# A change to a kernel

A Trainium2 kernel in Tile. Each change is traced through the code before it is run; then its result is given, and at the end why.

## The inputs

From the reference program:

~~~python
D_MODEL = 1024
BATCH = 1
SEQ = 256
DEPTH = 1
N_MEM = 256
NORM_EPS = 1e-6
NEG_INF = -1e30
MIX_WIDTH = D_MODEL
MOBA_WIDTH = MIX_WIDTH // 2
RET_WIDTH = MIX_WIDTH - MOBA_WIDTH
MOBA_HEAD_DIM = 64
MOBA_HEADS = MOBA_WIDTH // MOBA_HEAD_DIM
MOBA_BLOCK = 256
MOBA_TOPK = 3
MOBA_Q_BLOCK = 32
ROPE_THETA = 500000.0
ROPE_DIM = MOBA_HEAD_DIM // 4
RET_HEADS = 4
RET_V_DIM = RET_WIDTH // RET_HEADS
RET_QK_DIM = RET_V_DIM // 2
RET_CHUNK = 128
RET_THETA = 10000.0
CROSS_HEADS = 4
CROSS_HEAD_DIM = D_MODEL // CROSS_HEADS
D_FF = -(-8 * D_MODEL // (3 * 256)) * 256
W_MQ = MOBA_WIDTH
W_MK = MOBA_WIDTH
W_MV = MOBA_WIDTH
W_RQ = RET_HEADS * RET_QK_DIM
W_RK = RET_HEADS * RET_QK_DIM
W_RV = RET_WIDTH
W_RG = RET_WIDTH
IN_PROJ_WIDTH = W_MQ + W_MK + W_MV + W_RQ + W_RK + W_RV + W_RG
kernel_name = "hymba_moba_retnet_sandwich_layer"
_drawn_inputs = setup_inputs
def setup_inputs(seed: int = 0) -> dict:
    key = jax.random.key(seed)
    ks = jax.random.split(key, 16)
    def w(k, shape, fan_in):
        return jax.random.normal(k, shape, jnp.float32) * (fan_in ** -0.5)
    def gain(k):
        return 1.0 + 0.05 * jax.random.normal(k, (DEPTH, D_MODEL), jnp.float32)
    return {
        "x": jax.random.normal(ks[0], (BATCH, SEQ, D_MODEL), jnp.float32),
        "mem": jax.random.normal(ks[1], (BATCH, N_MEM, D_MODEL), jnp.float32),
        "g_pre_mix": gain(ks[2]),
        "w_in": w(ks[3], (DEPTH, D_MODEL, IN_PROJ_WIDTH), D_MODEL),
        "w_out": w(ks[4], (DEPTH, MIX_WIDTH, D_MODEL), MIX_WIDTH),
        "g_post_mix": gain(ks[5]),
        "g_pre_cross": gain(ks[6]),
        "g_mem": gain(ks[7]),
        "w_cq": w(ks[8], (DEPTH, D_MODEL, D_MODEL), D_MODEL),
        "w_ckv": w(ks[9], (DEPTH, D_MODEL, 2 * D_MODEL), D_MODEL),
        "w_co": w(ks[10], (DEPTH, D_MODEL, D_MODEL), D_MODEL),
        "g_post_cross": gain(ks[11]),
        "g_pre_ffn": gain(ks[12]),
        "w_gate_up": w(ks[13], (DEPTH, D_MODEL, 2 * D_FF), D_MODEL),
        "w_down": w(ks[14], (DEPTH, D_FF, D_MODEL), D_FF),
        "g_post_ffn": gain(ks[15]),
    }
def setup_inputs(seed=0):
    import zlib
    import numpy as np
    out = dict(_drawn_inputs(seed))
    spreads = {}
    factors = {}
    for name, (base, spread) in spreads.items():
        noise = np.random.default_rng([zlib.crc32(name.encode()), seed]).standard_normal(out[name].shape)
        drawn = base * np.exp(spread * noise) if base else spread * noise
        out[name] = __import__('jax').numpy.asarray(drawn.astype(out[name].dtype))
    for name, factor in factors.items():
        out[name] = (out[name] * factor).astype(out[name].dtype)
    return out
~~~

## The kernel

This version passes the check below. Parts that the changes do not touch are left out, as marked.

~~~python
from contextlib import ExitStack
import concourse.bass as bass
import concourse.tile as tile
from concourse import mybir
from concourse._compat import with_exitstack
F32 = mybir.dt.float32
F32R = mybir.dt.float32r
BF16 = mybir.dt.bfloat16
AF = mybir.ActivationFunctionType
ALU = mybir.AluOpType
AX = mybir.AxisListType
P = 128
D = 1024
EPS = 1e-6
MOBA_HEADS = 8
RET_HEADS = 4
CROSS_HEADS = 4
RING = 9
RAW = 6
FFN_Q = 64
HOMES = {1: ('kT', 'ret', 'qv', '21'), 2: ('qv', 'kT', 'ret', '21'), 3: ('qv', 'kT', 'ret', '21'), 4: ('kT', 'qv', 'ret', '12')}
SEVEN = tuple(HOMES)
ON_CHIP = (3, 4, 2, 1)
HOME_LOADS = "late-pool"
USE = 'r20 r21 d0 1:1 d1 1:2 1:5 d2 1:6 1:3 d3 1:7 d20 1:4 2:1 d21 2:2 d4 2:5 2:6 2:3 2:7 d5 2:4 3:1 3:2 d7 d9 d6 d8 3:5 3:6 3:3 3:7 d10 3:4 d11 d12 d13 d14 4:1 4:5 4:2 4:6 4:3 4:7 d15 4:4'.split()
SPLIT = 'r20 r21 d0 1:1 1:2 d1 1:5 d2 1:3 1:6 d3 1:7 1:4 d20 2:1 2:2 d4 d21 2:5 2:3 2:6 2:4 2:7 d5 3:2 3:1 d7 d6 d9 d8 3:5 3:3 3:6 3:4 3:7 d10 d12 d11 d14 d13 4:1 4:2 4:5 4:6 4:3 d15 4:7 4:4'.split()
DOWN_END = (16, 17, 18, 19)
FIRST_OUT = (0, 512, 768, 1024)
LAST_OUT = (0, 768, 1024)
ROW_TILES = tuple(int(what[1:]) for what in USE if what[0] == "r")
ROWS_AT = FFN_Q + 8
SEVEN_AT = ROWS_AT + 2 * len(ROW_TILES)
DOWN_AT = SEVEN_AT + 8 * len(SEVEN)
WAIT = {
    "cpb0": 2, "cpb1": 1, "cpv0": 7, "cpv1": 1, "cu0": 3, "cu1": 4, "ex_c0": 2, "ex_c1": 1, "ex_m00": 0,
    "ex_m10": 0, "ex_m11": 5, "f0_0": 8, "f0_1": 5, "g_add": 1, "g_silu": 5, "gate0": 3, "gate1": 6,
    "gp1": 5, "gp2": 0, "k_add": 0, "k_hl": 3, "lag": 2, "ret": 9, "low": 6, "mq": 0, "mb": 0, "mrow": 4, "ms": 21, "mst": 5,
    "nm_c0": 6, "nm_c1": 7, "nm_m00": 5, "nm_m10": 5, "nm_m11": 5, "pace": 58, "pv1": 2, "q_hl": 1, "ro0": 7,
    "ro1": 8, "rope_k0": 4, "rope_k1": 10, "rope_q0": 5, "rope_q1": 8, "rope_r0": 4, "rope_r1": 9, "rs": 0,
    "sc_c0": 0, "sc_c1": 0, "u0": 4, "u1": 3, "u2": 2, "u_add": 4, "u_mul": 4, "u_hl": 4, "xa_cross0": 0, "xa_cross1": 1,
    "xa_mix0": 8, "xa_mix1": 4, "near": 18, "now": 5, "sum": 3, "ts": 2, "ts0": 1, "ts1": 3, "s_silu": 4, "s_t0": 4, "s_mul": 1, "s_t1": 1, "xd": 4, "xh_cross0": 1, "xh_cross1": 1, "xh_mix0": 2, "xh_mix1": 2, "xn0": 2, "xn1": 2, "hold0": 1, "hold": 2, "hold_low": 3,
    "xs": 11, "fg0": 4, "fg1": 0, "xw_cross0": 4, "xw_cross1": 3, "xw_mix0": 4, "xw_mix1": 0,
}
WARM = 9
EARLY = 4
C_ID, C_MASK, C_MCOS, C_MSIN, C_RCOS, C_RSIN, C_DEC, C_END = 0, 128, 384, 416, 448, 576, 704, 1728
@with_exitstack
def tile_hybrid_layer(
    ctx: ExitStack,
    tc: tile.TileContext,
    gx: bass.AP,
    memT: bass.AP,
    x: bass.AP,
    mem: bass.AP,
# ... lines 55 to 58 left out
):
    nc = tc.nc
    ctx.enter_context(tc.manual_schedule())
    cpool = ctx.enter_context(tc.tile_pool(name="cpool", bufs=1))
    hlp = ctx.enter_context(tc.tile_pool(name="hlp", bufs=RING))
    rawp = ctx.enter_context(tc.tile_pool(name="rawp", bufs=RAW))
    stp = ctx.enter_context(tc.tile_pool(name="stp", bufs=1))
    t2k = ctx.enter_context(tc.tile_pool(name="t2k", bufs=7))
    p4 = ctx.enter_context(tc.tile_pool(name="p4", bufs=2))
    pt4 = ctx.enter_context(tc.tile_pool(name="pt4", bufs=3))
    actp = ctx.enter_context(tc.tile_pool(name="actp", bufs=1))
    sm = ctx.enter_context(tc.tile_pool(name="sm", bufs=12))
    psS = ctx.enter_context(tc.tile_pool(name="psS", bufs=1, space=bass.MemoryType.PSUM))
    psB = ctx.enter_context(tc.tile_pool(name="psB", bufs=3, space=bass.MemoryType.PSUM))
    psC = ctx.enter_context(tc.tile_pool(name="psC", bufs=1, space=bass.MemoryType.PSUM))
    def tok(t):
        return slice(t * P, (t + 1) * P)
    def tmp2k(name):
        return t2k.tile([P, 512], F32, tag="t2k", name=name)
    def small(name):
        return sm.tile([P, 8], F32, tag="sm", name=name)
    turn = [0]
    def accS(name, slot=None):
        if slot is None:
            slot = turn[0]
            turn[0] = (slot + 1) % 4
        return psS.tile([P, 512], F32, tag=f"S{slot}", name=name)
    def accB(name):
        return psB.tile([P, 512], F32, tag="B", name=name)
    def accC(name):
        return psC.tile([P, 4, P], F32, tag="C", name=name)
    cst = cpool.tile([P, C_DEC], F32, tag="cst", name="cst")
    xg = cpool.tile([P, 288], F32, tag="xg", name="xg")
    gp = xg[:, 0:32].rearrange("p (g k) -> p g k", g=4)
    x_sb = cpool.tile([P, 2, D], F32, tag="x", name="x_sb")
    junk = cpool.tile([P, D], BF16, tag="junk", name="junk")
    mhalf = cpool.tile([P, 8], F32, tag="mhalf", name="mhalf")
    ident = cst[:, C_ID:C_ID + P]
    mcos = cst[:, C_MCOS:C_MCOS + 32].rearrange("p (t d) -> p t d", t=2)
    msin = cst[:, C_MSIN:C_MSIN + 32].rearrange("p (t d) -> p t d", t=2)
    rcos = cst[:, C_RCOS:C_RCOS + 128].rearrange("p (t d) -> p t d", t=2)
    rsin = cst[:, C_RSIN:C_RSIN + 128].rearrange("p (t d) -> p t d", t=2)
    T = {}
    rstd = {}
    emitted = set()
    def need(*keys):
        missing = [k for k in keys if k not in emitted]
        assert not missing, missing
    def st_tile(name, tag):
        T[f"{name}_k"] = stp.tile([P, 8, 512], F32R, tag=tag, name=name)
        T[name] = T[f"{name}_k"].rearrange("p k (s m) -> p s k m", s=2)
    raws, hls = {}, {}
    items = [("w", q) for q in range(FFN_Q)]
    queue = []
    sums = {}
    def load_home(engine, g, home, part, w):
        if part == 0:
            sums[(g, home)] = actp.tile([P, 2, D], F32, tag=home, name=f"sum_{home}{g}")
        engine.dma_start(sums[(g, home)][:, part, :], weights[w])
    def load_weight():
        if not queue:
            return
        q = queue.pop(0)
        kind, w = items[q][:2]
        if kind == "w":
            raws[q] = rawp.tile([P, D], F32, tag="raw", name=f"raw{q}")
            nc.sync.dma_start(raws[q], weights[w])
        else:
            for key in firsts[q]:
                if key[:2] not in follows:
                    load_home(nc.sync, *key)
            load_weight()
    homes = {}
    ringed = []
    split_at = {}
    ret_kept = [1000, 1000]
    beside = {}
    firsts, follows, released = {}, {}, {}
    def free_home(q, i):
        if len(ringed) < RING or last_use[ringed[-RING]] + WAIT["lag"] <= i:
            return "hl"
        if q >= FFN_Q and ("oT", 7, 1) in emitted:
            for tag in ("qv", "kT", "ret") if q < FFN_Q + 8 else ("ret",) if not ret_kept[0] - WAIT["ret"] < q <= ret_kept[1] else ():
                if tag not in homes or last_use[homes[tag]] + WAIT["lag"] <= i:
                    return tag
        return None
    def split_weight(q, parts=1, home="hl"):
        kind = items[q][0]
        if kind == "w":
            raw = raws.pop(q)
        else:
            g, tag, part = items[q][2:5]
            raw = sums[(g, tag)][:, part, :]
        if home == "hl":
            ringed.append(q)
            h = hlp.tile([P, 2, D], F32R, tag="hl", name=f"hl{q}")
        else:
            homes[home] = q
            h = actp.tile([P, 2, D], F32R, tag=home, name=f"hl{q}")
        w = D // parts
        for i in range(parts):
            n = slice(i * w, (i + 1) * w)
            nc.scalar.activation(h[:, 0, n], raw[:, n], AF.Copy)
            nc.vector.tensor_tensor(out=h[:, 1, n], in0=raw[:, n], in1=h[:, 0, n].bitcast(F32), op=ALU.subtract)
        hls[q] = h
        split_at[q] = step_no[0]
        if kind != "w":
            plus, more = items[q][5:7]
            if plus is not None:
                nc.vector.tensor_tensor(out=raw, in0=raw, in1=sums[(g, plus)][:, part, :], op=ALU.add)
            if more is not None:
                nc.gpsimd.dma_start(raw, weights[more], accum_op=ALU.add)
            for key in released.get(q, ()):
                load_home(nc.gpsimd if HOME_LOADS == "late-pool" else nc.sync, *key)
        if kind == "w":
            load_weight()
    def inv_rms(key, ss0, ss1=None, n=1):
        v = small(f"v_{key}")
        if ss1 is None:
            nc.vector.tensor_scalar(v[:, :n], ss0, EPS, None, op0=ALU.add)
        else:
            nc.vector.tensor_scalar(v[:, :n], ss0, ss1, EPS, op0=ALU.add, op1=ALU.add)
        r = cpool.tile([P, 8], F32, tag=f"r_{key}", name=f"r_{key}")
        nc.gpsimd.tensor_tensor(out=r[:, :n], in0=v[:, :n], in1=mhalf[:, :n], op=ALU.pow)
        rstd[key] = r
        return r
    def mean_square(dst, src, n):
        nc.scalar.activation(junk[:, :n], src, AF.Square, scale=1.0 / 32.0, accum_out=dst)
    def gain_split(name, g, src, k):
        dst, cols = T[name], slice(0, 256)
        emitted.update(((name, k, 0), (name, k, 1)))
        nc.scalar.activation(dst[:, 0, k, cols], src, AF.Copy, scale=gp[:, g, k:k + 1])
        nc.vector.scalar_tensor_tensor(dst[:, 1, k, cols], src, gp[:, g, k:k + 1], dst[:, 0, k, cols].bitcast(F32),
                                       op0=ALU.mult, op1=ALU.subtract)
    def split4(name, k0, t, c, n=4):
        dst = T[name][:, 0] if name == "fT" else T[name]
        nc.scalar.activation(dst[:, 0, k0:k0 + n, tok(t)], c[:, :n, :], AF.Copy)
        nc.vector.tensor_tensor(out=dst[:, 1, k0:k0 + n, tok(t)], in0=c[:, :n, :],
                                in1=dst[:, 0, k0:k0 + n, tok(t)].bitcast(F32), op=ALU.subtract)
        emitted.update((name, k, t) for k in range(k0, k0 + n))
    def evac(dst, acc, r):
        nc.scalar.activation(dst, acc, AF.Copy, scale=r)
    def row_rms(key):
        T[f"R_{key}"] = cpool.tile([P, 256], F32, tag="R", name=f"R_{key}")
        c = accC(f"c_R_{key}")
        for t in range(2):
            nc.tensor.transpose(c[:, t, :], rstd[f"{key}{t}"][:, 0:1].to_broadcast([P, P]), ident)
        nc.scalar.activation(T[f"R_{key}"], c[:, 0:2, :].rearrange("p t k -> p (t k)"), AF.Copy)
    active = []
    step_no = [0]
    resumed = [0]
    def spawn(gen, wait=0):
        active.append([step_no[0] + wait, gen])
    def run_side():
        for item in list(active):
            while item[0] <= step_no[0]:
                resumed[0] += 1
                try:
                    item[0] = step_no[0] + next(item[1])
                except StopIteration:
                    active.remove(item)
                    break
# ... lines 221 to 240 left out
    def softmax_unit(key, n, keys, scale, fill, row=None, finish=None, after=None):
# ... lines 242 to 248 left out
        p = p4.tile([P, D], F32, tag="p4", name=f"p_{key}")
# ... lines 250 to 269 left out
        if finish is None:
            pt = pt4.tile([P, 8, P], F32, tag="pt4", name=f"ptT_{key}")
# ... lines 272 to 283 left out
    def masked_banks(t, g):
        keys = P * (t + 1)
        mask = cst[:, C_MASK + 256 - keys:C_MASK + 256]
        T[f"s_m{t}{g}"] = [accS(f"s_m{t}{g}{e}", e) for e in range(2)]
        wide = mask[:, None, :].to_broadcast([P, 512 // keys, keys])
        one, two = [s.rearrange("p (h k) -> p h k", k=keys) for s in T[f"s_m{t}{g}"]]
        nc.scalar.activation(one, wide, AF.Copy)
        nc.vector.tensor_copy(two, wide)
        yield 0
    def moba_unit(t, g, after=None):
# ... lines 294 to 310 left out
    def moba_units():
        yield from moba_unit(0, 0, masked_banks(1, 0))
        yield WAIT["u1"]
        yield from moba_unit(1, 0, masked_banks(1, 1))
        yield WAIT["u2"]
        yield from moba_unit(1, 1)
# ... lines 317 to 389 left out
        on = tmp2k(f"on{t}")
# ... lines 391 to 395 left out
    def ret_gate(t, acc):
        sg = tmp2k(f"rsg{t}")
        nc.scalar.activation(sg, acc, AF.Silu, scale=rstd[f"x{t}"][:, 0:1])
        on = T[f"ron{t}"]
        nc.vector.tensor_tensor(out=on, in0=on, in1=sg, op=ALU.mult)
        yield WAIT[f"gate{t}"]
        c = accC(f"c_ro{t}")
        for j in range(4):
            nc.tensor.transpose(c[:, j, :], on[:, j * P:(j + 1) * P], ident)
        split4("mixT", 4, t, c)
    posts = {}
    def load_gpost(i, wait=0):
        if wait:
            yield wait
        g = cpool.tile([P, D], F32, tag="gpost", name=f"gpost{i}")
        nc.sync.dma_start(g, gpost[i:i + 1, :].to_broadcast([P, D]))
        T["gpost"] = g
        yield 0
    def post_half(stage, t, half, acc):
        key = f"{stage}{t}"
        if key not in posts:
            posts[key] = (small(f"ss_{key}"), [None, None])
        ss, cg = posts[key]
        mean_square(ss[:, half:half + 1], acc, 512)
        cg[half] = tmp2k(f"cg_{key}{half}")
        nc.vector.tensor_tensor(out=cg[half], in0=acc, in1=T["gpost"][:, half * 512:(half + 1) * 512], op=ALU.mult)
    def post_add(stage, t):
        ss, cg = posts.pop(f"{stage}{t}")
        r = inv_rms(f"p_{stage}{t}", ss[:, 0:1], ss[:, 1:2])
        for half in range(2):
            xs = x_sb[:, t, half * 512:(half + 1) * 512]
            nc.vector.scalar_tensor_tensor(xs, cg[half], r[:, 0:1], xs, op0=ALU.mult, op1=ALU.add)
    def post_and_pre(stage, t, g, dst_name, key):
# ... lines 429 to 436 left out
        if stage == "cross":
            src = p4.tile([P, D], F32, tag="p4", name=f"xn{t}")
# ... lines 439 to 457 left out
    def tri(dst, a, b, start, stop):
        nc.tensor.matmul(dst, a[0], b[0], start=start, stop=False, skip_group_check=True)
        nc.tensor.matmul(dst, a[0], b[1], start=False, stop=False, skip_group_check=True)
        nc.tensor.matmul(dst, a[1], b[0], start=False, stop=stop, skip_group_check=True)
    def hi_lo(hi, lo, src):
        nc.scalar.activation(hi, src, AF.Copy)
        nc.vector.tensor_tensor(out=lo, in0=src, in1=hi.bitcast(F32), op=ALU.subtract)
    def half_tiles(name):
        return [pt4.tile([P, 4, 256], F32R, tag="pt4", name=f"{name}{i}") for i in range(2)]
    def cross_unit(t):
        def fill(s):
            qh, ql, kh, kl = T["cqh"], T["cql"], T["ckh"], T["ckl"]
            for h in range(4):
                for kk in range(2):
                    k = 2 * h + kk
                    tri(s[h // 2][:, (h % 2) * 256:(h % 2 + 1) * 256],
                        (qh[:, k, tok(t)], ql[k // 4][:, k % 4, tok(t)]), (kh[:, k, :], kl[:, k, :]), kk == 0, kk == 1)
                if h == 1:
                    yield WAIT[f"sc_c{t}"]
            emitted.add(f"cs{t}")
        def finish(b, src):
            if "pth" not in T:
                need("cs0", "cs1")
                T["pth"] = actp.tile([P, 8, 256], F32R, tag="ret", name="pth")
                T["ptl"] = half_tiles("ptl")
            hi_lo(T["pth"][:, 4 * b:4 * b + 4, tok(t)], T["ptl"][b][:, :, tok(t)], src)
            emitted.add(f"pc{t}{b}")
        return softmax_unit(f"c{t}", 4, 256, 0.0625, fill, rstd[f"x1{t}"], finish)
    def cross_pv(hp):
        need(f"pc0{hp}", f"pc1{hp}")
        for pair in range(2):
# ... lines 489 to 491 left out
            for i in range(2):
                n = slice((k0 + i) * P, (k0 + i + 1) * P)
                for mb in range(2):
                    tri(a[:, i, :], (T["cvh"][:, mb, n], T["cvl"][:, mb, n]),
                        (T["pth"][:, 2 * h + mb, :], T["ptl"][hp][:, 2 * pair + mb, :]), mb == 0, mb == 1)
            hi_lo(T["oT"][:, 0, k0:k0 + 2, :], T["oT"][:, 1, k0:k0 + 2, :], a)
            emitted.update(("oT", k0 + i, t) for i in range(2) for t in range(2))
            if pair == 0:
                yield WAIT[f"cpb{hp}"]
    def ffn_up(t, acc):
        f = tmp2k(f"f0_{t}")
        nc.vector.tensor_tensor(out=f, in0=acc, in1=T[f"sg0_{t}"], op=ALU.mult)
        yield WAIT[f"f0_{t}"]
        c = accC(f"c_f0_{t}")
        for i in range(4):
            nc.tensor.transpose(c[:, i, :], f[:, i * P:(i + 1) * P], ident)
        split4("fT", 0, t, c)
    def ffn_gate(t, acc):
        sg = tmp2k(f"sg0_{t}")
        nc.scalar.activation(sg, acc, AF.Silu)
        T[f"sg0_{t}"] = sg
        yield 0
    def ffn_gate_T(i, acc):
        buf = tmp2k(f"sg{i}")
        T[f"sg{i}"] = buf
        sg = buf[:, 0:256]
        nc.scalar.activation(sg, acc[:, 256:512], AF.Copy)
        yield WAIT["g_add"]
        nc.vector.tensor_tensor(out=sg, in0=acc[:, 0:256], in1=sg, op=ALU.add)
        yield WAIT["g_silu"]
        nc.scalar.activation(sg, sg, AF.Silu)
        emitted.add(f"sg{i}")
    def ffn_up_T(i, acc):
        buf = T.pop(f"sg{i}")
        f = buf[:, 256:512]
        nc.scalar.activation(f, acc[:, 256:512], AF.Copy)
        yield WAIT["u_add"]
        nc.vector.tensor_tensor(out=f, in0=acc[:, 0:256], in1=f, op=ALU.add)
        yield WAIT["u_mul"]
        need(f"sg{i}")
        nc.vector.tensor_tensor(out=f, in0=f, in1=buf[:, 0:256], op=ALU.mult)
        yield WAIT["u_hl"]
        if i == 20:
            T["f5"] = p4.tile([P, 2, 2, 256], F32R, tag="p4", name="f5")
        dst = T["f5"] if i >= 20 else T["fT"][:, (i // 4) % 2]
        hi_lo(dst[:, 0, i % 4, :], dst[:, 1, i % 4, :], f)
        emitted.update(("fT", i, t) for t in range(2))
        if i < 20:
            emitted.difference_update(("fT", i - 8, t) for t in range(2))
    def token_sums():
        T["comb"] = [(pt4 if i < 3 else p4).tile([P, 2, 4, P], F32R, tag="pt4" if i < 3 else "p4", name=f"comb{i}")
# ... lines 543 to 548 left out
            nc.vector.tensor_tensor(out=pair, in0=T["x2T"][:, 0, ks, :].bitcast(F32), in1=T["x2T"][:, 1, ks, :].bitcast(F32),
                                    op=ALU.add)
# ... lines 551 to 560 left out
    def token_operand(m, i):
        plain_k = {1: (2 * i, 0), 2: (2 * i + 1, 0), 4: (2 * i + 1, 1)}
        if m in plain_k:
            k, t = plain_k[m]
            return T["x2T"][:, 0, k, tok(t)], T["x2T"][:, 1, k, tok(t)]
        need(f"comb{i}")
        c = {7: 0, 5: 1, 6: 2, 3: 3}[m]
        return T["comb"][i][:, 0, c, :], T["comb"][i][:, 1, c, :]
    def f_store(g, t, f):
        c = accC(f"c_f{g}_{t}")
        for i in range(4):
            nc.tensor.transpose(c[:, i, :], f[:, i * P:(i + 1) * P], ident)
        dst = T["fT"][:, g % 2]
        nc.scalar.activation(dst[:, 0, :, tok(t)], c, AF.Copy)
        nc.vector.tensor_tensor(out=dst[:, 1, :, tok(t)], in0=c, in1=dst[:, 0, :, tok(t)].bitcast(F32), op=ALU.subtract)
        emitted.update(("fT", 4 * g + i, t) for i in range(4))
        emitted.difference_update(("fT", 4 * g - 8 + i, t) for i in range(4))
    parts = {}
    def seven_done(g, m, acc):
        if m in (1, 5, 6):
            parts[(g, m)] = tmp2k(f"s{m}_{g}")
            nc.scalar.activation(parts[(g, m)], acc, AF.Copy)
        elif m == 2:
            f = parts[(g, 1)]
            nc.vector.tensor_tensor(out=f, in0=acc, in1=f, op=ALU.add)
            yield WAIT["s_silu"]
            nc.scalar.activation(f, f, AF.Silu)
            emitted.add(("silu", g))
        elif m == 3:
            need(("silu", g))
            f = parts[(g, 6)]
            nc.vector.tensor_tensor(out=f, in0=acc, in1=f, op=ALU.subtract)
            nc.vector.tensor_tensor(out=f, in0=f, in1=parts[(g, 1)], op=ALU.mult)
            yield WAIT["s_t0"]
            f_store(g, 0, f)
        elif m == 7:
            nc.vector.tensor_tensor(out=parts[(g, 5)], in0=parts[(g, 5)], in1=acc, op=ALU.subtract)
        else:
            sg = tmp2k(f"sg1_{g}")
            nc.scalar.activation(sg, acc, AF.Silu)
            yield WAIT["s_mul"]
            nc.vector.tensor_tensor(out=sg, in0=parts[(g, 5)], in1=sg, op=ALU.mult)
            yield WAIT["s_t1"]
            f_store(g, 1, sg)
        yield 0
    def final(t, n):
        nc.sync.dma_start(out[tok(t), n], x_sb[:, t, n])
# ... lines 608 to 630 left out
    def out_done(c, t, acc):
        post_half("mix", t, c, acc)
        if c == 1:
            spawn(post_and_pre("mix", t, 1, "x1T", "x1"))
            if t == 1:
                spawn(load_gpost(1, WAIT["gp1"]))
    def k_done(i, acc):
        kf = tmp2k(f"kf{i}")[:, 0:256]
        nc.scalar.activation(kf, acc[:, 256:512], AF.Copy)
        yield WAIT["k_add"]
        nc.vector.tensor_tensor(out=kf, in0=acc[:, 0:256], in1=kf, op=ALU.add)
        nc.vector.tensor_tensor(out=kf, in0=kf, in1=T["R_mem"], op=ALU.mult)
        yield WAIT["k_hl"]
        hi_lo(T["ckh"][:, i, :], T["ckl"][:, i, :], kf)
    def cq_done(i, acc):
        qf = tmp2k(f"qf{i}")[:, 0:256]
        nc.scalar.activation(qf, acc[:, 256:512], AF.Copy)
        yield WAIT["k_add"]
        nc.vector.tensor_tensor(out=qf, in0=acc[:, 0:256], in1=qf, op=ALU.add)
        yield WAIT["k_hl"] if i < 7 else WAIT["q_hl"]
        hi_lo(T["cqh"][:, i, :], T["cql"][i // 4][:, i % 4, :], qf)
        emitted.add(f"cq{i}")
        if i == 7:
            need(*[f"cq{k}" for k in range(8)])
            for t in range(2):
                spawn(cross_unit(t), WAIT[f"cu{t}"])
    def v_done(c, t, acc):
        if "cvh" not in T:
            need("cs0", "cs1")
            T["cvh"] = actp.tile([P, 2, D], F32R, tag="kT", name="cvh")
            T["cvl"] = actp.tile([P, 2, D], F32R, tag="qv", name="cvl")
        n = slice(c * 512, (c + 1) * 512)
        r = rstd[f"mem{t}"][:, 0:1]
        evac(T["cvh"][:, t, n], acc, r)
        nc.vector.scalar_tensor_tensor(T["cvl"][:, t, n], acc, r, T["cvh"][:, t, n].bitcast(F32), op0=ALU.mult,
                                       op1=ALU.subtract)
        if t == 1:
            spawn(cross_pv(c), WAIT[f"cpv{c}"])
    def co_done(c, t, acc):
        post_half("cross", t, c, acc)
        if c == 1:
            spawn(post_and_pre("cross", t, 3, "x2T", "x2"))
            if t == 1:
                spawn(load_gpost(2, WAIT["gp2"]))
# ... lines 675 to 689 left out
    def last_done(a, b, src):
        if not ends:
            T["cg"] = p4.tile([P, D], F32, tag="p4", name="cg_ffn1")
# ... lines 693 to 708 left out
    nq = [0]
    def col_steps(order, tiles, done, st, skip=0):
        count, seen = {}, {}
        for c, _ in order:
            count[c] = count.get(c, 0) + 1
        base = nq[0]
        nq[0] += len(order)
        seqs = [(i, t) for ts in tiles for i in range(len(order)) for t in ts]
        for i, t in seqs:
            c, kp = order[i]
            s = seen.get((c, t), 0)
            seen[(c, t)] = s + 1
            if i < skip:
                continue
            steps.append(("col", base + i, t, st, kp, (c, t), s == 0, s + 1 == count[c], done))
    def row_steps(tiles, done, st):
        for i in tiles:
            for half in range(2):
                steps.append(("row", nq[0], half, st, i, done))
            nq[0] += 1
    def plain(chunks):
        return [(c, kp) for c in chunks for kp in range(4)]
    both = [(0, 1)]
    first_then = [(0,), (1,)]
    starts = {}
    def mark(name):
        starts[name] = len(steps)
# ... lines 736 to 746 left out
    for c in range(2):
        col_steps([(c, kp) for kp in (2, 3, 0, 1)], both, out_done, "mixT")
    mark("k")
    row_steps(range(8), k_done, "memT")
    mark("cq")
    row_steps(range(8), cq_done, "x1T")
    mark("v")
    col_steps(plain([0, 1]), both, v_done, "memT")
    mark("co")
    col_steps([(0, 0), (0, 1), (1, 0), (1, 1), (0, 2), (0, 3), (1, 2), (1, 3)], first_then, co_done, "oT")
    mark("ffn")
    def gu_first(c, t, acc):
        if c == 0:
            spawn(ffn_gate(t, acc), WAIT[f"fg{t}"])
        else:
            spawn(ffn_up(t, acc))
    def gu_done(i, acc):
        return ffn_up_T(i - 100, acc) if i >= 100 else ffn_gate_T(i, acc)
    col_steps(plain([0, 1]), first_then, gu_first, "x2T")
    items += [("w", q) for q in range(FFN_Q, FFN_Q + 8)]
    def add(q_item):
        items.append(q_item)
        return len(items) - 1
    def seven_items(g, w0):
        b = {"11": w0, "12": w0 + 2, "21": w0 + 4, "22": w0 + 6}
        one, two, three = HOMES[g][:3]
        held = HOMES[g][3] if three else None
        here = g in ON_CHIP
        plus = {1: three if held == "12" else None, 5: two if here else None, 6: three if held == "21" else None,
                3: three if held == "12" else None}
        more = {1: "12", 5: "22", 6: "21", 3: "12"}
        chain = {m: (kind, w, home, plus.get(m), None if plus.get(m) else more.get(m))
                 for m, kind, w, home in ((1, "first", "11", one), (3, "first", "22", two), (5, "sum", None, one),
                                          (6, "sum", None, one), (7, "sum", None, two), (4, "sum", None, one))}
        if held == "21":
            chain[2] = ("first", "21", three, None, None)
        if held == "12":
            for part in range(2):
                beside[(g, one, part)] = (three, b["12"] + part)
        made = {(2, part): ("w", b["21"] + part) for part in range(2)}
        for m, (kind, source, home, plus, more) in chain.items():
            for part in range(2):
                made[(m, part)] = (kind, b[source] + part if source else None, g, home, part, plus,
                                   None if more is None else b[more] + part, m)
        return made
    def seven_step(g, m, part, q):
        acc = {1: "X", 6: "X", 7: "X", 4: "X", 2: "Z", 5: "Y", 3: "Y"}[m]
        begin = part == 0 and m in (1, 2, 5)
        steps.append(("seven", q, g, m, part, acc, begin))
    place = {}
    made = {g: seven_items(g, SEVEN_AT + 8 * n) for n, g in enumerate(SEVEN)}
    for what in SPLIT + [f"d{k}" for k in DOWN_END]:
        if what[0] == "r":
            w = ROWS_AT + 2 * ROW_TILES.index(int(what[1:]))
            place[what] = [add(("w", w + up)) for up in range(2)]
        elif what[0] == "d":
            place[what] = add(("w", DOWN_AT + int(what[1:])))
        else:
            place[what] = [add(made[int(what[0])][(int(what[2]), part)]) for part in range(2)]
    for what in USE:
# ... lines 807 to 814 left out
        else:
            for part in range(2):
                seven_step(int(what[0]), int(what[2]), part, place[what][part])
    blocks = [(place[f"d{k}"], k) for k in DOWN_END]
    for q, k in blocks:
        steps.append(("down", q, 0, k // 4, k % 4, (0, 1)))
    for half, piece in ((1, (0, 256)), (0, (0, 512)), (1, (256, 512))):
        for q, k in blocks:
            steps.append(("down", q, 1, k // 4, k % 4, (half,), piece))
    NQ = len(items)
    kept = [q for q, item in enumerate(items) if item[0] != "w" and "ret" in (item[3], item[5])]
    if kept:
        ret_kept[:] = kept[0], kept[-1]
    loads, last_read = {}, {}
    for q, item in enumerate(items):
        if item[0] == "w":
            continue
        kind, w, g, home, part, plus = item[:6]
        if kind == "first":
            firsts[q] = [(g, home, part, w)]
            if (g, home, part) in beside:
                firsts[q].append((g, beside[(g, home, part)][0], part, beside[(g, home, part)][1]))
            for key in firsts[q]:
                loads.setdefault(key[:2], []).append(key)
# ... lines 839 to 847 left out
    last_use, first_use = {}, {}
    for i, s in enumerate(steps):
        last_use[s[1]] = i
# ... lines 851 to 854 left out
    after = {}
    for q, item in enumerate(items):
# ... lines 857 to 859 left out
    raws[0] = rawp.tile([P, D], F32, tag="raw", name="raw0")
    nc.scalar.dma_start(raws[0][:, 0:512], weights[0, :, 0:512])
    xr = [p4.tile([P, 4, 256], F32, tag="p4", name=f"xr{i}") for i in range(2)]
# ... lines 863 to 865 left out
    def one(n):
        return nc.const_aps.tensor(1.0, [P, n], BF16)
    for _ in range(WARM):
        nc.tensor.matmul(warm, one(P), one(512), start=True, stop=True)
    qv = actp.tile([P, 2048], F32, tag="qv", name="qv")
    T["qT"] = qv[:, 0:1024].rearrange("p (j m) -> p j m", j=4)
    T["mv"] = qv[:, 1024:2048].rearrange("p (t d) -> p t d", t=2)
    kr = actp.tile([P, 2048], F32, tag="kT", name="kr")
# ... lines 874 to 876 left out
    rvd = actp.tile([P, 2048], F32, tag="ret", name="rvd")
# ... lines 878 to 881 left out
    raws[1] = rawp.tile([P, D], F32, tag="raw", name="raw1")
    nc.sync.dma_start(xg, gx[:, 0:288])
    nc.sync.dma_start(raws[0][:, 512:1024], weights[0, :, 512:1024])
    nc.sync.dma_start(raws[1][:, 0:512], weights[1, :, 0:512])
    nc.sync.dma_start(raws[1][:, 512:1024], weights[1, :, 512:1024])
    nc.sync.dma_start(xr[0][:, 2:4, :], gx[:, 544:1056].rearrange("p (k m) -> p k m", k=2))
    queue[:] = [q for q in range(2, len(items)) if items[q][0] in ("w", "first")]
    load_weight()
    load_weight()
    nc.sync.dma_start(xr[1], gx[:, 1056:2080].rearrange("p (k m) -> p k m", k=4))
    load_weight()
    def x_split(*ks):
        for k in ks:
            gain_split("xT", 0, xr[k // 4][:, k % 4, :], k)
    def mem_stats():
        mn = []
        for t in range(2):
            m = pt4.tile([P, D], F32, tag="pt4", name=f"memn{t}")
# ... lines 900 to 910 left out
    def x_load():
        for t in range(2):
            nc.sync.dma_start(x_sb[:, t, :], x[tok(t), :])
        nc.sync.dma_start(cst[:, :C_DEC], consts[:, :C_DEC])
        yield 0
    def x_stats():
        for t in range(2):
            ss = small(f"ss_x{t}")
            mean_square(ss[:, 0:1], x_sb[:, t, :], D)
            inv_rms(f"x{t}", ss[:, 0:1])
        yield 0
    def mem_split():
        mr = [p4.tile([P, 4, 256], F32, tag="p4", name=f"mr{i}") for i in range(2)]
        for i in range(2):
            nc.sync.dma_start(mr[i], memT[:, 4 * i:4 * i + 4, :])
        yield 4
        st_tile("memT", "stA")
        for k in range(8):
            gain_split("memT", 2, mr[k // 4][:, k % 4, :], k)
            yield 1
    raw = raws.pop(0)
    hls[0] = hlp.tile([P, 2, D], F32R, tag="hl", name="hl0")
# ... lines 933 to 948 left out
    accs, downs = {}, {}
    for i, s in enumerate(steps):
# ... lines 951 to 953 left out
        if i == starts["k"]:
            st_tile("x1T", "stB")
            T["ckh"] = actp.tile([P, 8, 256], F32R, tag="kT", name="ckh")
            T["ckl"] = actp.tile([P, 8, 256], F32R, tag="qv", name="ckl")
        if i == starts["cq"]:
            T["cqh"] = actp.tile([P, 8, 256], F32R, tag="ret", name="cqh")
            T["cql"] = half_tiles("cql")
        if i == starts["v"]:
            st_tile("oT", "stB")
        if i == starts["co"]:
            st_tile("x2T", "stA")
        if i == starts["ffn"]:
            f = stp.tile([P, 2, 2, 4, 256], F32R, tag="stB", name="fT")
# ... lines 967 to 977 left out
        elif s[0] == "col":
# ... lines 979 to 983 left out
            for kk in range(2):
# ... lines 985 to 987 left out
                xl = T[st][:, 1, k, tok(t)]
                nc.tensor.matmul(acc, xh, h[:, 0, kk, :], start=(first and kk == 0), stop=False)
                nc.tensor.matmul(acc, xh, h[:, 1, kk, :], start=False, stop=False)
                nc.tensor.matmul(acc, xl, h[:, 0, kk, :], start=False, stop=(last and kk == 1))
            if last:
                del accs[key]
                done(key[0], t, acc)
        elif s[0] == "row":
            _, q, half, st, nt, done = s
            if half == 0:
                accs["row"] = accB(f"acc{i}")
            acc = accs["row"]
            if half == 0:
                need(*[(st, k, t) for k in range(8) for t in range(2)])
# ... lines 1002 to 1004 left out
            ops = [(k, 1) for k in wide] + [(k, 0) for k in narrow]
            if q % 2 and half == 0:
                ops = ops[2:] + ops[:2]
            for k, w in ops:
# ... lines 1009 to 1018 left out
        elif s[0] == "down":
            _, q, t, j, kk, halves = s[:6]
            c0, c1 = s[6] if len(s) > 6 else (0, 512)
            for half in halves:
# ... lines 1023 to 1033 left out
                bank = acc[:, c0:c1]
                nc.tensor.matmul(bank, fh, wh, start=first, stop=False, skip_group_check=True)
                nc.tensor.matmul(bank, fh, wl, start=False, stop=False, skip_group_check=True)
                nc.tensor.matmul(bank, fl, wh, start=False, stop=last, skip_group_check=True)
                if last and t:
                    last_done(half * 512 + c0, half * 512 + c1, bank)
                elif last:
                    down_done(half, acc)
        elif s[0] == "seven":
            _, q, g, m, part, name, begin = s
            if begin:
                accs[(g, name)] = accB(f"{name.lower()}{g}")
            acc = accs[(g, name)]
            h = hls[q].rearrange("p s (k n) -> p s k n", k=2)
            for kk in range(2):
                xh, xl = token_operand(m, 2 * part + kk)
                end = part == 1 and kk == 1
                for n, (a, w) in enumerate(((xh, 0), (xh, 1), (xl, 0))):
                    nc.tensor.matmul(acc, a, h[:, w, kk, :], start=begin and kk == 0 and n == 0, stop=end and n == 2,
                                     skip_group_check=True)
            if part == 1:
                spawn(seven_done(g, m, accs[(g, name)]))
        if i in opening:
            opening[i]()
        if i in late:
            spawn(late[i]())
        run_side()
        quiet = resumed[0] == 0
        resumed[0] = 0
        if pending_split:
            q = pending_split[0]
            paced = q <= 2 + WAIT["pace"] * 0.01 * i
            home = free_home(q, i)
            hold = 0 <= i - starts["ffn"] + WAIT["hold0"] < WAIT["hold"] and q - s[1] > WAIT["hold_low"]
            if q >= FFN_Q + 8:
                paced = q not in after or split_at[after[q]] + WAIT["sum"] <= i
                near = due[q] - i <= (WAIT["near"] if i - split_at[q - 1] >= 2 else WAIT["now"])
            else:
                near = q - s[1] <= WAIT["low"]
            if paced and home and not hold and (quiet or near):
                split_weight(pending_split.pop(0), 2 if q < 4 else 1, home)
    step_no[0] += 1000
    run_side()
    assert not active and not pending_split
def _layout(inputs):
    import numpy as np
    a = {k: np.asarray(v) for k, v in inputs.items()}
    def cols(w, c0, order, n=512):
        return [w[kp * 256:(kp + 1) * 256, c0:c0 + n].reshape(2, P, n).transpose(1, 0, 2).reshape(P, 2 * n)
                for kp in order]
    k4 = range(4)
    blocks = []
# ... lines 1086 to 1094 left out
    def rows(w, i):
        return [w[:, i * P:(i + 1) * P].reshape(8, P, P).transpose(1, 0, 2).reshape(P, D)]
# ... lines 1097 to 1102 left out
    for half in range(2):
        for c in range(2):
            blocks += cols(w_co, c * 512, (2 * half, 2 * half + 1))
    gu, dn = a["w_gate_up"][0], a["w_down"][0]
    ff = dn.shape[0]
    def gate_up(tiles):
        return [b for i in tiles for b in rows(gu, i) + rows(gu, ff // P + i)]
    def quarter(k_half, c0):
        ks = [2 * i + k_half for i in range(4)]
        return [np.concatenate([gu[k * P:(k + 1) * P, c0:c0 + 512] for k in ks[2 * b:2 * b + 2]], axis=1) for b in range(2)]
    def seven(j):
        return [b for k_half in range(2) for c0 in (512 * j, ff + 512 * j) for b in quarter(k_half, c0)]
    blocks += cols(gu, 0, k4) + cols(gu, ff, k4) + gate_up(ROW_TILES)
    for j in SEVEN:
        blocks += seven(j)
    blocks += [dn[k * P:(k + 1) * P] for k in range(ff // P)]
    weights = np.stack(blocks)
    def tiles_T(v):
        return np.ascontiguousarray(v[0].T.reshape(8, P, 256).transpose(1, 0, 2))
    gpre = np.stack([a["g_pre_mix"][0], a["g_pre_cross"][0], a["g_mem"][0], a["g_pre_ffn"][0]])
    gpre = np.ascontiguousarray(gpre.reshape(4, 8, P).transpose(2, 0, 1))
# ... lines 1124 to 1154 left out
def kernel(**inputs):
# ... lines 1156 to 1161 left out
    for name, v in _layout(inputs).items():
        arrays[f"in_{name}_dram"] = v
        args.append(nc.dram_tensor(f"in_{name}_dram", v.shape, _mybir.dt.from_np(v.dtype), kind="ExternalInput").ap())
    args.append(nc.dram_tensor("out_0_dram", (256, D), _mybir.dt.float32, kind="ExternalOutput").ap())
# ... lines 1166 to 1170 left out
~~~

## The check

Each version is built for the chip and then run in the instruction-level simulator with its race detector on. The run must end, and the outputs must be finite and agree with the reference within bounds. A version can fail by a data race, a semaphore race, a deadlock, NaN or inf, wrong values, a read of memory that it has not written, or a refusal by the build. The simulator fills memory that was never written with NaN and refuses most reads of bytes that still belong to an earlier tile. Tile gives a tile its slot at its first write; tiles of one tag take their slots in the order in which the code first writes them, while other ready work may be reordered; a deadlock over slots is found when the kernel is built.

## Change 1, to the kernel above

~~~diff
--- before.py
+++ after.py
@@ -18,17 +18,18 @@
 RING = 9
 RAW = 6
 FFN_Q = 64
-HOMES = {1: ('kT', 'ret', 'qv', '21'), 2: ('qv', 'kT', 'ret', '21'), 3: ('qv', 'kT', 'ret', '21'), 4: ('kT', 'qv', 'ret', '12')}
+HOMES = {0: ('kT', 'qv', None, ''), 1: ('ret', 'qv', None, ''), 2: ('qv', 'kT', 'ret', '21'), 3: ('qv', 'kT', 'ret', '21'), 4: ('kT', 'qv', 'ret', '12')}
 SEVEN = tuple(HOMES)
 ON_CHIP = (3, 4, 2, 1)
 HOME_LOADS = "late-pool"
-USE = 'r20 r21 d0 1:1 d1 1:2 1:5 d2 1:6 1:3 d3 1:7 d20 1:4 2:1 d21 2:2 d4 2:5 2:6 2:3 2:7 d5 2:4 3:1 3:2 d7 d9 d6 d8 3:5 3:6 3:3 3:7 d10 3:4 d11 d12 d13 d14 4:1 4:5 4:2 4:6 4:3 4:7 d15 4:4'.split()
-SPLIT = 'r20 r21 d0 1:1 1:2 d1 1:5 d2 1:3 1:6 d3 1:7 1:4 d20 2:1 2:2 d4 d21 2:5 2:3 2:6 2:4 2:7 d5 3:2 3:1 d7 d6 d9 d8 3:5 3:3 3:6 3:4 3:7 d10 d12 d11 d14 d13 4:1 4:2 4:5 4:6 4:3 d15 4:7 4:4'.split()
+USE = '0:1 1:1 0:2 1:2 r20 r21 0:5 0:6 0:3 0:7 0:4 1:5 d20 1:6 d0 1:3 d1 1:7 d2 1:4 d21 2:1 d3 2:2 d4 2:5 2:6 2:3 2:7 d5 2:4 3:1 d7 3:2 d9 d6 d8 3:5 3:6 3:3 3:7 d10 3:4 d11 d12 d13 d14 4:1 4:5 4:2 4:6 4:3 4:7 d15 4:4'.split()
+SPLIT = '0:1 1:1 0:2 1:2 r20 r21 0:5 0:6 0:3 0:7 0:4 1:5 d20 1:6 d0 1:3 d1 1:7 d2 1:4 d21 2:1 d3 2:2 d4 2:5 2:6 2:3 2:7 d5 2:4 3:1 d7 3:2 d9 d6 d8 3:5 3:6 3:3 3:7 d10 3:4 d11 d12 d13 d14 4:1 4:5 4:2 4:6 4:3 4:7 d15 4:4'.split()
+LEAD = 4
 DOWN_END = (16, 17, 18, 19)
 FIRST_OUT = (0, 512, 768, 1024)
 LAST_OUT = (0, 768, 1024)
 ROW_TILES = tuple(int(what[1:]) for what in USE if what[0] == "r")
-ROWS_AT = FFN_Q + 8
+ROWS_AT = FFN_Q
 SEVEN_AT = ROWS_AT + 2 * len(ROW_TILES)
 DOWN_AT = SEVEN_AT + 8 * len(SEVEN)
 WAIT = {
@@ -38,7 +39,7 @@
     "nm_c0": 6, "nm_c1": 7, "nm_m00": 5, "nm_m10": 5, "nm_m11": 5, "pace": 58, "pv1": 2, "q_hl": 1, "ro0": 7,
     "ro1": 8, "rope_k0": 4, "rope_k1": 10, "rope_q0": 5, "rope_q1": 8, "rope_r0": 4, "rope_r1": 9, "rs": 0,
     "sc_c0": 0, "sc_c1": 0, "u0": 4, "u1": 3, "u2": 2, "u_add": 4, "u_mul": 4, "u_hl": 4, "xa_cross0": 0, "xa_cross1": 1,
-    "xa_mix0": 8, "xa_mix1": 4, "near": 18, "now": 5, "sum": 3, "ts": 2, "ts0": 1, "ts1": 3, "s_silu": 4, "s_t0": 4, "s_mul": 1, "s_t1": 1, "xd": 4, "xh_cross0": 1, "xh_cross1": 1, "xh_mix0": 2, "xh_mix1": 2, "xn0": 2, "xn1": 2, "hold0": 1, "hold": 2, "hold_low": 3,
+    "xa_mix0": 8, "xa_mix1": 4, "near": 18, "now": 5, "sum": 3, "ts": 0, "ts0": 1, "ts1": 1, "s_silu": 4, "s_t0": 4, "s_mul": 1, "s_t1": 1, "xd": 4, "xh_cross0": 1, "xh_cross1": 1, "xh_mix0": 2, "xh_mix1": 2, "xn0": 2, "xn1": 2, "hold0": 1, "hold": 2, "hold_low": 3,
     "xs": 11, "fg0": 4, "fg1": 0, "xw_cross0": 4, "xw_cross1": 3, "xw_mix0": 4, "xw_mix1": 0,
 }
 WARM = 9
@@ -69,7 +70,7 @@
     actp = ctx.enter_context(tc.tile_pool(name="actp", bufs=1))
     sm = ctx.enter_context(tc.tile_pool(name="sm", bufs=12))
     psS = ctx.enter_context(tc.tile_pool(name="psS", bufs=1, space=bass.MemoryType.PSUM))
-    psB = ctx.enter_context(tc.tile_pool(name="psB", bufs=3, space=bass.MemoryType.PSUM))
+    psB = ctx.enter_context(tc.tile_pool(name="psB", bufs=1, space=bass.MemoryType.PSUM))
     psC = ctx.enter_context(tc.tile_pool(name="psC", bufs=1, space=bass.MemoryType.PSUM))
     def tok(t):
         return slice(t * P, (t + 1) * P)
@@ -77,14 +78,21 @@
         return t2k.tile([P, 512], F32, tag="t2k", name=name)
     def small(name):
         return sm.tile([P, 8], F32, tag="sm", name=name)
-    turn = [0]
+    turn = [0, 0]
     def accS(name, slot=None):
         if slot is None:
             slot = turn[0]
             turn[0] = (slot + 1) % 4
         return psS.tile([P, 512], F32, tag=f"S{slot}", name=name)
-    def accB(name):
-        return psB.tile([P, 512], F32, tag="B", name=name)
+    def accB(name, slot=None):
+        if slot is None:
+            slot = turn[1]
+            turn[1] = (slot + 1) % 3
+        return psB.tile([P, 512], F32, tag=f"B{slot}", name=name)
+    def home_bank(g, name):
+        if g == 0 and name != "Z":
+            return accS(f"{name.lower()}{g}", {"X": 2, "Y": 3}[name])
+        return accB(f"{name.lower()}{g}", {"X": 0, "Z": 2 if g == 1 else 1, "Y": 2}[name])
     def accC(name):
         return psC.tile([P, 4, P], F32, tag="C", name=name)
     cst = cpool.tile([P, C_DEC], F32, tag="cst", name="cst")
@@ -118,7 +126,8 @@
     def load_weight():
         if not queue:
             return
-        q = queue.pop(0)
+        free = ("oT", 7, 1) in emitted
+        q = queue.pop(next(n for n, q in enumerate(queue) if free or items[q][0] == "w"))
         kind, w = items[q][:2]
         if kind == "w":
             raws[q] = rawp.tile([P, D], F32, tag="raw", name=f"raw{q}")
@@ -131,15 +140,15 @@
     homes = {}
     ringed = []
     split_at = {}
-    ret_kept = [1000, 1000]
+    kept = {}
     beside = {}
     firsts, follows, released = {}, {}, {}
     def free_home(q, i):
         if len(ringed) < RING or last_use[ringed[-RING]] + WAIT["lag"] <= i:
             return "hl"
         if q >= FFN_Q and ("oT", 7, 1) in emitted:
-            for tag in ("qv", "kT", "ret") if q < FFN_Q + 8 else ("ret",) if not ret_kept[0] - WAIT["ret"] < q <= ret_kept[1] else ():
-                if tag not in homes or last_use[homes[tag]] + WAIT["lag"] <= i:
+            for tag, (a, b) in kept.items():
+                if not a - WAIT["ret"] < q <= b and (tag not in homes or last_use[homes[tag]] + WAIT["lag"] <= i):
                     return tag
         return None
     def split_weight(q, parts=1, home="hl"):
@@ -498,19 +507,6 @@
             emitted.update(("oT", k0 + i, t) for i in range(2) for t in range(2))
             if pair == 0:
                 yield WAIT[f"cpb{hp}"]
-    def ffn_up(t, acc):
-        f = tmp2k(f"f0_{t}")
-        nc.vector.tensor_tensor(out=f, in0=acc, in1=T[f"sg0_{t}"], op=ALU.mult)
-        yield WAIT[f"f0_{t}"]
-        c = accC(f"c_f0_{t}")
-        for i in range(4):
-            nc.tensor.transpose(c[:, i, :], f[:, i * P:(i + 1) * P], ident)
-        split4("fT", 0, t, c)
-    def ffn_gate(t, acc):
-        sg = tmp2k(f"sg0_{t}")
-        nc.scalar.activation(sg, acc, AF.Silu)
-        T[f"sg0_{t}"] = sg
-        yield 0
     def ffn_gate_T(i, acc):
         buf = tmp2k(f"sg{i}")
         T[f"sg{i}"] = buf
@@ -577,14 +573,15 @@
         emitted.difference_update(("fT", 4 * g - 8 + i, t) for i in range(4))
     parts = {}
     def seven_done(g, m, acc):
-        if m in (1, 5, 6):
+        if m == 1:
+            accs[(g, "Z")] = home_bank(g, "Z")
+            nc.scalar.activation(accs[(g, "Z")], acc, AF.Copy)
+        elif m in (5, 6):
             parts[(g, m)] = tmp2k(f"s{m}_{g}")
             nc.scalar.activation(parts[(g, m)], acc, AF.Copy)
         elif m == 2:
-            f = parts[(g, 1)]
-            nc.vector.tensor_tensor(out=f, in0=acc, in1=f, op=ALU.add)
-            yield WAIT["s_silu"]
-            nc.scalar.activation(f, f, AF.Silu)
+            parts[(g, 1)] = tmp2k(f"s1_{g}")
+            nc.scalar.activation(parts[(g, 1)], acc, AF.Silu)
             emitted.add(("silu", g))
         elif m == 3:
             need(("silu", g))
@@ -755,15 +752,8 @@
     mark("co")
     col_steps([(0, 0), (0, 1), (1, 0), (1, 1), (0, 2), (0, 3), (1, 2), (1, 3)], first_then, co_done, "oT")
     mark("ffn")
-    def gu_first(c, t, acc):
-        if c == 0:
-            spawn(ffn_gate(t, acc), WAIT[f"fg{t}"])
-        else:
-            spawn(ffn_up(t, acc))
     def gu_done(i, acc):
         return ffn_up_T(i - 100, acc) if i >= 100 else ffn_gate_T(i, acc)
-    col_steps(plain([0, 1]), first_then, gu_first, "x2T")
-    items += [("w", q) for q in range(FFN_Q, FFN_Q + 8)]
     def add(q_item):
         items.append(q_item)
         return len(items) - 1
@@ -791,7 +781,7 @@
         return made
     def seven_step(g, m, part, q):
         acc = {1: "X", 6: "X", 7: "X", 4: "X", 2: "Z", 5: "Y", 3: "Y"}[m]
-        begin = part == 0 and m in (1, 2, 5)
+        begin = part == 0 and m in (1, 5)
         steps.append(("seven", q, g, m, part, acc, begin))
     place = {}
     made = {g: seven_items(g, SEVEN_AT + 8 * n) for n, g in enumerate(SEVEN)}
@@ -822,9 +812,9 @@
         for q, k in blocks:
             steps.append(("down", q, 1, k // 4, k % 4, (half,), piece))
     NQ = len(items)
-    kept = [q for q, item in enumerate(items) if item[0] != "w" and "ret" in (item[3], item[5])]
-    if kept:
-        ret_kept[:] = kept[0], kept[-1]
+    for tag in ("qv", "kT", "ret"):
+        used = [q for q, item in enumerate(items) if item[0] != "w" and tag in (item[3], item[5])]
+        kept[tag] = used[0], used[-1]
     loads, last_read = {}, {}
     for q, item in enumerate(items):
         if item[0] == "w":
@@ -885,7 +875,8 @@
     nc.sync.dma_start(raws[1][:, 0:512], weights[1, :, 0:512])
     nc.sync.dma_start(raws[1][:, 512:1024], weights[1, :, 512:1024])
     nc.sync.dma_start(xr[0][:, 2:4, :], gx[:, 544:1056].rearrange("p (k m) -> p k m", k=2))
-    queue[:] = [q for q in range(2, len(items)) if items[q][0] in ("w", "first")]
+    queue[:] = sorted((q for q in range(2, len(items)) if items[q][0] in ("w", "first")),
+                      key=lambda q: q if items[q][0] == "w" else q - LEAD + 0.5)
     load_weight()
     load_weight()
     nc.sync.dma_start(xr[1], gx[:, 1056:2080].rearrange("p (k m) -> p k m", k=4))
@@ -995,7 +986,7 @@
         elif s[0] == "row":
             _, q, half, st, nt, done = s
             if half == 0:
-                accs["row"] = accB(f"acc{i}")
+                accs["row"] = accB(f"acc{i}", 1 + q % 2)
             acc = accs["row"]
             if half == 0:
                 need(*[(st, k, t) for k in range(8) for t in range(2)])
@@ -1042,7 +1033,7 @@
         elif s[0] == "seven":
             _, q, g, m, part, name, begin = s
             if begin:
-                accs[(g, name)] = accB(f"{name.lower()}{g}")
+                accs[(g, name)] = home_bank(g, name)
             acc = accs[(g, name)]
             h = hls[q].rearrange("p s (k n) -> p s k n", k=2)
             for kk in range(2):
@@ -1065,7 +1056,7 @@
             paced = q <= 2 + WAIT["pace"] * 0.01 * i
             home = free_home(q, i)
             hold = 0 <= i - starts["ffn"] + WAIT["hold0"] < WAIT["hold"] and q - s[1] > WAIT["hold_low"]
-            if q >= FFN_Q + 8:
+            if q >= FFN_Q:
                 paced = q not in after or split_at[after[q]] + WAIT["sum"] <= i
                 near = due[q] - i <= (WAIT["near"] if i - split_at[q - 1] >= 2 else WAIT["now"])
             else:
@@ -1112,7 +1103,7 @@
         return [np.concatenate([gu[k * P:(k + 1) * P, c0:c0 + 512] for k in ks[2 * b:2 * b + 2]], axis=1) for b in range(2)]
     def seven(j):
         return [b for k_half in range(2) for c0 in (512 * j, ff + 512 * j) for b in quarter(k_half, c0)]
-    blocks += cols(gu, 0, k4) + cols(gu, ff, k4) + gate_up(ROW_TILES)
+    blocks += gate_up(ROW_TILES)
     for j in SEVEN:
         blocks += seven(j)
     blocks += [dn[k * P:(k + 1) * P] for k in range(ff // P)]
~~~

### Trace

1. Hunks in order.
   - HOMES/USE/SPLIT: a group 0 is added (kT, qv). Group 1 moves to ret, qv with no third home. The up-front columns are replaced. LEAD is 4, ROWS_AT is 64, SEVEN_AT is 68.
   - WAIT: ts 2→0, ts1 3→1.
   - psB: one tag with bufs=3 becomes tags B0..B2 with bufs=1. home_bank chooses PSUM banks for X, Y, Z.
   - load_weight: home loads are skipped until ("oT",7,1) is emitted.
   - kept/free_home: the kept interval is now per tag.
   - ffn_up, ffn_gate, gu_first and 8 items are removed.
   - seven_done: m=1 copies X into Z's bank; m=2 reads Silu straight from it.
   - seven_step: no start on m=2.
   - kept loop; sorted queue; row bank 1+q%2; home_bank in the step; FFN_Q bound; weight blocks.

2. PSUM space. S0..S3 are 4 banks, B0..B2 are 3, C is 1: eight 2 KiB banks, as before. This closes by the sum.

3. Weight indices. `blocks += gate_up(ROW_TILES)` gives 4 blocks at 64..67, `ROWS_AT = FFN_Q`. Seven groups start at 68, 8 each for j=0..4, ending at 107; DOWN_AT = 68+40 = 108. Host and kernel agree. Group 0 covers gate columns 0..511, the ones the removed `cols(gu, 0, k4)` covered, and f_store(0,..) writes fT chunks 0..3, which ffn_up used to write. No output chunk loses its producer.

4. Does the Z seed accumulate? `nc.scalar.activation(accs[(g, "Z")], acc, AF.Copy)` is an fp32 ScalarE write to PSUM, a legal operand. The m=2 matmuls then run with start False throughout. The Trainium skill's PSUM page says ScalarE writes do not change the written bits, and a matmul without the first flag adds only where the bit is set. So bits must be set over all 512 columns of B1 and B2. The k and cq row steps use `accB(f"acc{i}", 1 + q % 2)`, eight consecutive q each, so both banks are used. k_done and cq_done read `acc[:, 0:256]` and `acc[:, 256:512]` on 128 partitions, so both halves were written by matmuls, and a matmul write sets the bits of its columns. Any complete later group leaves them set too.

5. Middle trips of the seed: Z0 is B1, Z1 is B2, Z2..Z4 are B1. Between them come r20/r21 (B1, B2) and Y1.. (B2, begin at m=5, 512 columns). Every one of these leaves all columns set. Z2's previous content in B1 is Z0 or a row accumulator. The seed adds everywhere, giving acc1+acc2, which equals the old sum `in0=acc, in1=f`. Does X survive? The copy only reads X; m=6, 7 and 4 still accumulate onto it with start False, as before.

6. Is accs[(g,"Z")] present at the m=2 step? seven_done runs within the same step's run_side (spawn wait 0), and m=1 has no yield before the copy. USE starts `0:1 1:1 0:2 1:2`, so Z0 exists two items before use. Closed by `while item[0] <= step_no[0]`.

7. Bank lifetimes. X0 is S2, Y0 is S3, X1 is B0, Z0 is B1, Z1 is B2. r20 starts after 1:2; both Silu reads are already issued, so B1 and B2 are releasable. Y0 starts at 0:5 and is last read at 0:3; X0 is last read at 0:4. The first down step, d20, comes after 0:4 and 1:5, so the down steps ask for no S bank while X0/Y0 have unissued readers. Y1 takes B2 at 1:5, after r21. X2 takes B0 at 2:1, after 1:4. No cycle appears. Down's own bank choice is partly left out.

8. t2k has 7 slots. Group 0/1 interleaving keeps s1_1 live from 1:2 to 1:3. Order, leaving out the tiles of `token_sums`: s1_0, s1_1, sg20, sg21, s5_0, s6_0, sg1_0, s5_1, s6_1. If slots turned strictly round-robin, a later tile would want the slot of s1_1, which is read only with s6_1. Slots come from a free pool, and sg20 and sg21 are done by then, so s6_1 has a free slot. At most about five are live.

9. x2T readiness. The m=1 and m=2 operands have no need() check. co_done for t=0 spawns post_and_pre 9 steps before 0:1; for t=1 it spawns 9 steps before the r20 step, which demands all sixteen x2T keys by `need`. The listed cross waits xa+xw+xn+xh total 7 for both t. post_and_pre is partly left out, so the exact placement is not provable, but the margin looks consistent.

10. fT reuse. d0..d3 read half 0 and all precede 2:2, before f_store(2,..). d4, d5, d7, d6 precede 3:5, before f_store(3,..). f_store(0,0) follows 0:3 by 4 steps, f_store(0,1) follows 0:4 by 2, and d0 comes after 1:5, d20, 1:6. Ready.

11. Home loads. Items 64,65 have key 60.5 and 61.5 but wait for oT. cross_pv(1) spawns at co-1 with cpv1=1 and cpb1=1, so the emission falls at co+1, before that step's split. Inside the step loop, load_weight runs only on a "w" split. Item 63 is the last "w" before 64. Would it split before co+1? Ring: item 54 ends at co-3, plus lag 2 allows co-1. The near rule fires at s[1]=57, that is co+1; earlier needs a quiet step, and co-2, co+0 and co+1 have cross_pv resumptions. Step co-1 may be quiet, and then only if 62 had already gone. If 63 did go early, item 64 would find no sums entry and the build would stop. This depends on unseen side-work; it stays a possible fault, not a shown one.

12. Order of m=5 and m=3. Group 1's m=5 adds `sums[(g, plus)]` with plus = qv ('22'), loaded before 1:3's own split. Group 1's qv follows group 0's, whose last item is 0:7, before 1:5, so the load is issued first. Group 0 has no plus, being outside ON_CHIP. The sum chain still has 22 in qv at m=5, because `more` for m=3 comes later.

13. free_home: the kT interval from 64 and the ret interval from 66 forbid ring tiles there during the sums. qv may hold items 64..71 before its load at 80; the load then waits for PE steps whose weights were already queued. No cycle is seen.

14. Weighing. The riskiest new access is the unstarted accumulation onto a ScalarE seed; the row groups on B1 and B2 close it by leaving every bit set. The remaining doubts are build-time ones: the home load at item 63 and the tuned waits. No fault follows from the printed lines, so a pass is forecast.

Verdict before the run: it passes the check (chance of passing: 68 in 100).

### Result

The version passed the check.

## Why change 1 passed

A near version deadlocked:

~~~text
DeadlockException: Deadlock detected!
Tile cvh_1791 (needed by I-1793, InstActivation from kernel.py::208) is waiting for a slot of tag 'kT' of pool 'actp' (bufs=1); all of that tag's slots are held by sum_kT0_1681.
Tile raw63_1814 (needed by I-1815, InstDMACopy from kernel.py::133) is waiting for a slot of tag 'raw' of pool 'rawp' (bufs=6); all of that tag's slots are held by raw57_1601, raw58_1632, raw59_1658, raw60_1670, raw61_1683, raw62_1799.
If the tiles on a line above must be live at the same time, raise bufs= for their tag or give some of them another tag.
  line 1156, in kernel: with _tile.TileContext(nc) as tc:
~~~

From that version to this one:

~~~diff
--- before.py
+++ after.py
@@ -93,5 +93,5 @@
         if g == 0 and name != "Z":
             return accS(f"{name.lower()}{g}", {"X": 2, "Y": 3}[name])
-        return accB(f"{name.lower()}{g}", {"X": 0, "Z": 1, "Y": 2}[name])
+        return accB(f"{name.lower()}{g}", {"X": 0, "Z": 2 if g == 1 else 1, "Y": 2}[name])
     def accC(name):
         return psC.tile([P, 4, P], F32, tag="C", name=name)
@@ -127,5 +127,6 @@
         if not queue:
             return
-        q = queue.pop(0)
+        free = ("oT", 7, 1) in emitted
+        q = queue.pop(next(n for n, q in enumerate(queue) if free or items[q][0] == "w"))
         kind, w = items[q][:2]
         if kind == "w":
@@ -986,5 +987,5 @@
             _, q, half, st, nt, done = s
             if half == 0:
-                accs["row"] = accB(f"acc{i}")
+                accs["row"] = accB(f"acc{i}", 1 + q % 2)
             acc = accs["row"]
             if half == 0:
~~~

The easiest place to break is the `actp` tag `kT`, which has one slot. Group 0's first sum tile lives there, after `ckh` and then `cvh`. The sorted queue with `LEAD = 4` gives item 64 the key 60.5, so its load stands just after item 60's, while `cvh` still has to be written and read.

What holds is `free = ("oT", 7, 1) in emitted`, with the pop that takes only "w" items until then. `cross_pv` emits that key after its last `cvh` reads, so `sum_kT0` is first written after `cvh` in code order.

The near version popped the queue head. Its message fits: `cvh_1791`, wanted by an activation (likely `evac` in `v_done`), waits for `kT`, held by `sum_kT0_1681`. `raw63` waits behind raw57 to raw62, whose splits likely cannot finish, being queued behind the stuck work. The sum's readers come later still, so neither side moves. The deciding rule, first-write order on a one-slot tag, comes from the code and the message.

The Z and row-bank edits do not appear in that message. With Z0 and Z1 both in B1, the seed at `1:1` would ask for a slot that `0:2` still needs: likely a second stall.

On a chip. No chip run of this version is shown, and a pass in the simulator leaves that open.

The trace in hindsight. Step 11 decided it: it found the `oT` gate and correctly placed the last emission at co+1. It stopped short of `cvh` holding `kT`, the conflict the gate closes, and step 14 named the ScalarE seed as riskiest instead.

Step 8 is false in "At most about five are live": at the second step of `0:6`, s1_0, s1_1, sg20, sg21, s5_0 and s6_0 are six, since sg20 lives 4+4+4 steps past its up product. This is likely, as the row-tile step lines are left out; seven slots still suffice.

Steps 7, 9 and 12 lean on left-out lines (down's banks, `post_and_pre`, release order). The pass settles step 11's missing-sums doubt and step 9's margin for this build.

To carry over. When a prefetch queue is reordered so that loads into a one-slot tag come earlier, find the tag's previous tile and check that the load is coded after that tile's last read, or at least after its first write and with nothing that this read needs queued behind the load, not merely ahead of its own use.
